# A change to a kernel

A Trainium2 kernel in raw Bass. Each change is traced through the code before it is run; then its result is given, and at the end why.

## The inputs

From the reference program:

~~~python
D_MODEL = 1024
BATCH = 1
SEQ = 512
DEPTH = 2
RET_HEADS = 4
RET_DK = 64
RET_DV = 128
RET_THETA = 10000.0
ATT_HEADS = 4
ATT_DIM = 64
ROPE_THETA = 500000.0
ROPE_DIMS = ATT_DIM // 4
DILATED_BRANCHES = ((128, 1), (512, 4), (2048, 16))
ATT_BLOCK = 128
MLSTM_HEADS = 4
MLSTM_DIM = 64
CONV_WIDTH = 4
CHUNK = 128
MIX_WIDTH = RET_HEADS * RET_DV + ATT_HEADS * ATT_DIM + MLSTM_HEADS * MLSTM_DIM
IN_SPLITS = (RET_HEADS * RET_DK, RET_HEADS * RET_DK, RET_HEADS * RET_DV, RET_HEADS * RET_DV,
             ATT_HEADS * ATT_DIM, ATT_HEADS * ATT_DIM, ATT_HEADS * ATT_DIM,
             MLSTM_HEADS * MLSTM_DIM, MLSTM_HEADS * MLSTM_DIM, MLSTM_HEADS * MLSTM_DIM,
             MLSTM_HEADS * MLSTM_DIM, MLSTM_HEADS, MLSTM_HEADS)
W_IN_COLS = sum(IN_SPLITS)
PEER_HEADS = 8
PEER_NKEYS = 128
PEER_EXPERTS = PEER_NKEYS * PEER_NKEYS
PEER_QDIM = 256
PEER_TOPK = 16
PEER_TOKEN_BLOCK = 128
PLE_DIM = 256
DN_ALPHA = (2 * DEPTH) ** 0.25
LN_EPS = 1e-5
def setup_inputs(seed: int = 0) -> dict:
    key = jax.random.key(seed)
    ks = jax.random.split(key, 24)
    nrm = lambda k, shape, s: jax.random.normal(k, shape, jnp.float32) * s
    mls_q = MLSTM_HEADS * MLSTM_DIM
    b_if = jnp.concatenate([
        nrm(ks[4], (DEPTH, MLSTM_HEADS), 0.1),
        jnp.broadcast_to(jnp.linspace(3.0, 6.0, MLSTM_HEADS), (DEPTH, MLSTM_HEADS)) + nrm(ks[5], (DEPTH, MLSTM_HEADS), 0.1),
    ], axis=-1)
    return {
        "x": nrm(ks[0], (BATCH, SEQ, D_MODEL), 1.0),
        "p": nrm(ks[1], (DEPTH, BATCH, SEQ, PLE_DIM), 1.0),
        "w_in": nrm(ks[2], (DEPTH, D_MODEL, W_IN_COLS), D_MODEL ** -0.5),
        "conv_w": nrm(ks[3], (DEPTH, CONV_WIDTH, 2 * mls_q), CONV_WIDTH ** -0.5),
        "b_if": b_if,
        "ret_norm_g": 1.0 + nrm(ks[6], (DEPTH, RET_HEADS * RET_DV), 0.02),
        "mlstm_norm_g": 1.0 + nrm(ks[7], (DEPTH, mls_q), 0.02),
        "w_out": nrm(ks[8], (DEPTH, MIX_WIDTH, D_MODEL), MIX_WIDTH ** -0.5 * DN_BETA),
        "ln1_g": 1.0 + nrm(ks[9], (DEPTH, D_MODEL), 0.02),
        "ln1_b": nrm(ks[10], (DEPTH, D_MODEL), 0.02),
        "peer_wq": nrm(ks[11], (DEPTH, D_MODEL, PEER_HEADS * PEER_QDIM), D_MODEL ** -0.5),
        "peer_keys": nrm(ks[12], (DEPTH, PEER_HEADS, 2, PEER_NKEYS, PEER_QDIM // 2), (PEER_QDIM // 2) ** -0.5),
        "peer_u": nrm(ks[13], (DEPTH, PEER_EXPERTS, D_MODEL), D_MODEL ** -0.5),
        "peer_v": nrm(ks[14], (DEPTH, PEER_EXPERTS, D_MODEL), DN_BETA),
        "ple_wg": nrm(ks[15], (DEPTH, D_MODEL, D_MODEL), D_MODEL ** -0.5),
        "ple_bg": nrm(ks[16], (DEPTH, D_MODEL), 0.02),
        "ple_wp": nrm(ks[17], (DEPTH, PLE_DIM, D_MODEL), PLE_DIM ** -0.5 * DN_BETA),
        "ln2_g": 1.0 + nrm(ks[18], (DEPTH, D_MODEL), 0.02),
        "ln2_b": nrm(ks[19], (DEPTH, D_MODEL), 0.02),
    }
def setup_inputs(seed=0):
    import zlib
    import numpy as np
    out = dict(_drawn_inputs(seed))
    spreads = {}
    factors = {'mlstm_norm_g': 3.024, 'ple_bg': 7.134, 'ret_norm_g': 2.677}
    for name, (base, spread) in spreads.items():
        noise = np.random.default_rng([zlib.crc32(name.encode()), seed]).standard_normal(out[name].shape)
        drawn = base * np.exp(spread * noise) if base else spread * noise
        out[name] = __import__('jax').numpy.asarray(drawn.astype(out[name].dtype))
    for name, factor in factors.items():
        out[name] = (out[name] * factor).astype(out[name].dtype)
    return out
~~~

## The kernel

This version passes the check below. Parts that the changes do not touch are left out, as marked.

~~~python
import math
from contextlib import ExitStack
import numpy as np
import concourse.bass as bass
from concourse import mybir
F32 = mybir.dt.float32
U32 = mybir.dt.uint32
ALU = mybir.AluOpType
ACT = mybir.ActivationFunctionType
AX_X = mybir.AxisListType.X
P = 128
DEPTH, SEQ, D = 2, 512, 1024
NB = SEQ // P
KT = D // P
H = 4
DK, DV = 64, 128
AD = 64
ROPE_HALF = AD // 4 // 2
GROUPS = {
    "ret_qk": (0, 512), "ret_v": (512, 512), "ret_g": (1024, 512), "att_qk": (1536, 512),
    "att_v": (2048, 256), "ml_qk": (2304, 512), "ml_vo": (2816, 512),
}
GATE_COL = 3328
W_ORDER = ["ret_qk", "ret_v", "att_qk", "att_v", "ml_qk", "ml_vo", "ret_g"]
PH, NKEYS, QD, TOPK = 8, 128, 256, 16
EXPERTS = NKEYS * NKEYS
# ... lines 27 to 30 left out
LOWEST = -3.0e38
TRI = [(NB - i) * P for i in range(NB)]
TRI_AT = [sum(TRI[:i]) for i in range(NB)]
STRIPS = sum(TRI)
ROWS_AT = [sum((i + 1) * P for i in range(j)) for j in range(NB)]
# ... lines 36 to 43 stand in the diff
       ("att_v", 0), ("ret_pv", 3), ("att_tr", 0), ("att_tr", 1), ("att_v", 1), ("ret_norm", 0),
       ("att_tr", 2), ("att_tr", 3), ("att_v", 2), ("att_v", 3), ("gate_cols", 0),
# ... lines 46 to 62 stand in the diff
def bank_turns():
    used, turns = [0, 0], {}
    for step, i in MIXER_STEPS:
        ring, n = BANKS_OF.get(step, (0, 0))
        for j in range(n):
            turns[step, i, j] = (4 * ring + used[ring] % 4, used[ring] // 4 + 1)
            used[ring] += 1
    return turns
def tables():
    pos = np.arange(SEQ, dtype=np.float32)
    def rope(half, theta):
        inv = np.float32(theta) ** (-np.arange(half, dtype=np.float32) / np.float32(half))
        ang = pos[:, None] * inv[None, :]
# ... lines 76 to 79 left out
    after = col - row
# ... lines 81 to 96 left out
def build(nc, a, out):
    turns = bank_turns()
    keep_w, mixer_w = a["keep"].shape[1], a["mixer"].shape[1]
    with ExitStack() as ctx:
        def sb(name, shape, dt=F32):
            return ctx.enter_context(nc.sbuf_tensor(name, shape, dt))
        def sem(name):
            return ctx.enter_context(nc.semaphore(name))
        keep = sb("keep", [P, keep_w])
        ident, ones, iota16 = keep[:, 0:P], keep[:, P:2 * P], keep[:, 2 * P:2 * P + TOPK]
        x = sb("x", [P, NB, D])
        xT = sb("xT", [P, KT, SEQ])
# ... lines 109 to 111 left out
        layer_row = sb("layer_row", [P, 1])
# ... lines 113 to 124 left out
        def take(n):
            at[0] += n
            assert at[0] <= ARENA, at[0]
            return arena[:, at[0] - n:at[0]]
        WB = KT * 512
# ... lines 130 to 141 left out
        ret_v = take(NB * 512).rearrange("p (b c) -> p b c", b=NB)
# ... lines 143 to 153 left out
        gi, gf, gt, gB = (ret_gate[0:H, n, :] for n in range(4))
# ... lines 155 to 160 left out
        rope_a = take(2 * 8 * 2 * ROPE_HALF).rearrange("p (s c) -> p s c", s=2)
        rot = [probs[0][:, 0:512], probs[1][:, 0:512]]
        rot_b = [probsT[0][:, 0:512], probsT[1][:, 0:512]]
        att_rows4 = [probs[n // 2][:, (n % 2) * 512:(n % 2 + 1) * 512] for n in range(NB)]
        PADW = SEQ + 3
# ... lines 166 to 173 stand in the diff
        diag = take(DR * P).rearrange("p (s c) -> p s c", s=DR)
        pT = take(2 * SEQ).rearrange("p (k t) -> p k t", k=2)
        wp = take(2 * PC).rearrange("p (k c) -> p k c", k=2)
        bg = take(D)
        ple_s = take(NB * PC)
        rest = take(256)
        pairs = take(256)
        pairs2 = take(256)
        onehot = take(2 * TOPK * TOPK)
        top = take(2 * TOPK).rearrange("p (x k) -> p x k", x=2)
        topi_f = take(2 * TOPK).rearrange("p (x k) -> p x k", x=2)
        best = take(TOPK)
        rank_f = take(2 * TOPK).rearrange("p (x k) -> p x k", x=2)
        chosen = take(2 * TOPK).rearrange("p (x k) -> p x k", x=2)
        row_f = take(TOPK)
        neg_best = take(NB)
        gsum = take(NB)
        grec = take(1)
        gexp = take(NB * TOPK).rearrange("p (b k) -> p b k", b=NB)
        dots = take(2 * TOPK).rearrange("p (s k) -> p s k", s=2)
        act_d = take(TOPK)
        wgt = take(2 * TOPK).rearrange("p (s k) -> p s k", s=2)
        topi = sb("topi", [P, 2, TOPK], U32)
        pos = sb("pos", [P, TOPK], U32)
        rank = sb("rank", [P, 2, TOPK], U32)
        rows = sb("rows", [P, NB, TOPK], U32)
        bank = [ctx.enter_context(nc.psum_tensor(f"bank{n}", [P, 512], F32)) for n in range(8)]
        first = sem("layer_sems_first")
        bank_full = [sem(f"bank_full{n}") for n in range(8)]
        bank_free = [sem(f"bank_free{n}") for n in range(8)]
        w_in_sem = [sem(f"w_landed{n}") for n in range(2)]
        tables_in, params_in, gate_w_in = sem("tables_in"), sem("params_in"), sem("gate_w_in")
        pads_clear, vones_set = sem("pads_clear"), sem("vones_set")
        xT_ready = sem("xT_ready")
        rope_terms, rot_rows, att_copied, att_rotated = (sem(n) for n in ("rope_terms", "rot_rows", "att_copied", "att_rotated"))
        ret_qkT_ready, ret_v_ready, att_qkT_ready, att_v_ready = (sem(n) for n in ("ret_qkT_ready", "ret_v_ready", "att_qkT_ready", "att_v_ready"))
        pad_filled, conv_done, ml_qkT_ready, ml_v_ready, ml_o_ready, ml_o_scaled = (sem(n) for n in ("pad_filled", "conv_done", "ml_qkT_ready", "ml_v_ready", "ml_o_ready", "ml_o_scaled"))
        gate_abs, gate_log, gates_ready, gate_cols_ready, gate_exp = (sem(n) for n in ("gate_abs", "gate_log", "gates_ready", "gate_cols_ready", "gate_exp"))
        ret_strip, ret_raw, var_ready, std_ready, ret_normed = (sem(n) for n in ("ret_strip", "ret_raw", "var_ready", "std_ready", "ret_normed"))
        att_masked, att_probs, att_probsT, att_done = (sem(n) for n in ("att_masked", "att_probs", "att_probsT", "att_done"))
        ml_expo, ml_weight, ml_strip, mix_ml = (sem(n) for n in ("ml_expo", "ml_weight", "ml_strip", "mix_ml"))
        ret_silu, mix_ret = sem("ret_silu"), sem("mix_ret")
        mixT_ready, x1_ready, x1T_ready = sem("mixT_ready"), sem("x1_ready"), sem("x1T_ready")
        acc_started = sem("acc_started")
# ... lines 218 to 223 stand in the diff
        arrived = sem("arrived")
        u_in = [sem(f"u_in{n}") for n in range(UR)]
        v_in = [sem(f"v_in{n}") for n in range(VR)]
        layer_done = sem("layer_done")
        passed = sem("passed")
        keep_in, x_in, out_done = sem("keep_in"), sem("x_in"), sem("out_done")
# ... lines 230 to 232 left out
        assert not any(number(s) in layer_range for s in (*u_in, *v_in, layer_done, passed, keep_in, x_in, out_done))
        flat = {n: a[n].rearrange("l r c -> (l r) c") for n in ("w_in", "w_out", "peer_wq", "ple_wg", "ple_wp", "pT")}
        def fill(e, step, i, n=0):
# ... lines 236 to 239 left out
        def filled(step, i, n=0):
            return bank_full[turns[step, i, n][0]]
        def step_done(step, i, n=0):
            b, turn = turns[step, i, n]
            return bank_full[b], turn
        def read(e, step, i, n=0):
# ... lines 246 to 248 left out
        def freed(step, i, n=0):
# ... lines 250 to 314 left out
        def _(e):
            with e.Fori(0, DEPTH) as l:
                for b in range(NB):
                    e.memset(ml_v[:, b, :, AD:AD + 1], 1.0).then_inc(vones_set, 1)
                for step, i in MIXER_STEPS:
                    if step == "ret_qk":
                        if i >= 2:
                            e.wait_ge(*step_done("ret_tr", i - 2))
                        e.wait_ge(rope_terms, i + 1)
                        e.tensor_tensor(rot[i % 2], rot[i % 2], rot_b[i % 2], ALU.add).then_inc(rot_rows, 1)
# ... lines 325 to 328 left out
                    elif step == "ml_vo":
                        e.wait_ge(params_in, 80)
                        e.wait_ge(ml_o_ready, i + 1)
                        e.tensor_tensor(ml_o[:, i, :], ml_o[:, i, :], normg[:, H * DV:], ALU.mult).then_inc(ml_o_scaled, 1)
                    elif step == "ret_g":
                        e.wait_ge(ret_silu, i + 1)
                        e.tensor_tensor(ret_gate[:, i, :], ret_gate[:, i, :], normg[:, 0:H * DV], ALU.mult)
# ... lines 336 to 351 stand in the diff
        def _(e):
            e.wait_ge(keep_in, 16)
            with e.Fori(0, DEPTH) as l:
                gw = flat["w_in"][bass.ds(l * D, D), GATE_COL:GATE_COL + 2 * H]
                e.dma_start(gate_w[:, :, :], gw.rearrange("(k p) c -> p k c", p=P)).then_inc(gate_w_in, 16)
                e.dma_start(gate_b[:, :], a["gate_b"].rearrange("l h c -> (l h) c")[bass.ds(l * H, H), :]).then_inc(gate_w_in, 16)
                e.dma_start(convw.rearrange("p g w -> p (g w)"), a["conv_w"].rearrange("l p c -> (l p) c")[bass.ds(l * P, P), :]).then_inc(gate_w_in, 16)
                for step, i in MIXER_STEPS:
                    if step == "xt" and i % 2 == 0:
# ... lines 361 to 377 stand in the diff
                    elif step == "att_qk":
                        if i == 0:
                            e.wait_ge(*step_done("ret_tr", NB - 1))
                        e.copy(att_rows4[i], read(e, step, i)[:, :]).then_inc(freed(step, i), 1)
                        e.drain()
                        e.sem_inc(att_copied, 1)
                    elif step == "att_v":
                        e.copy(att_v[:, i, :], read(e, step, i)[:, 0:256]).then_inc(freed(step, i), 1)
                        e.drain()
                        e.sem_inc(att_v_ready, 1)
                    elif step == "ret_pv":
                        src = read(e, step, i).rearrange("p (b c) -> p b c", b=NB)
                        e.copy(acc[:, :, i * DV:(i + 1) * DV], src).then_inc(freed(step, i), 1)
                        e.drain()
                        e.sem_inc(ret_raw, 1)
# ... lines 393 to 405 left out
                    elif step == "att_s":
                        for j in range(NB):
                            pr = probs[i % 2][:, ROWS_AT[j]:ROWS_AT[j] + (j + 1) * P]
                            e.wait_ge(att_masked, i * NB + j + 1)
                            e.activation(pr, pr, ACT.Exp, scale=-1.0, bias=nmax[:, i, j:j + 1], accum_out=den[:, i, j:j + 1]).then_inc(att_probs, 1)
                    elif step == "ml_vo":
                        if i == 0:
                            e.wait_ge(vones_set, NB)
                        src = read(e, step, i)
# ... lines 415 to 424 left out
                    elif step == "ret_g":
                        e.activation(ret_gate[:, i, :], read(e, step, i)[:, :], ACT.Silu).then_inc(freed(step, i), 1)
                        e.drain()
                        e.sem_inc(ret_silu, 1)
                    elif step == "ml_norm":
                        e.wait_ge(var_ready, 2)
                        e.sqrt(rstd[:, :], rstd[:, :]).then_inc(std_ready, 1)
                    elif step == "mix_tr" :
                        src = read(e, step, i, 1).rearrange("p (k t) -> p k t", k=4)
                        e.copy(xT[:, 4:8, i * P:(i + 1) * P], src).then_inc(freed(step, i, 1), 1)
                        e.drain()
                        e.sem_inc(mixT_ready, 1)
                    elif step == "out":
                        e.wait_ge(var_ready, 3 + i)
                        e.sqrt(lnr[:, :], lnr[:, :]).then_inc(std_ready, 1)
                    elif step == "x1_tr":
                        for n in range(2):
                            src = read(e, step, i, n).rearrange("p (k t) -> p k t", k=4)
# ... lines 443 to 448 stand in the diff
                    e.drain()
# ... lines 450 to 457 stand in the diff
                for b in range(NB):
                    e.mul(acc[:, b, :], x[:, b, :], ALPHA).then_inc(acc_started, 1)
                def head(h, more):
                    for b in range(NB):
                        n = h * NB + b
                        e.wait_ge(u_free, n * TOPK + (UR + TOPK))
                        e.activation(act_d, dots[:, b % 2, :], ACT.Gelu).then_inc(gelu_done, 1)
                        if more or b == 0:
                            e.wait_ge(chosen_rows, n + NB)
                            choice((b + NB - 1) % NB)
                        if b == 0 and more:
                            e.wait_ge(q_full, h + 2)
                            queries()
                        if not more:
# ... lines 472 to 474 left out
                            for m in range(2):
                                ins = e.activation(ple_s[:, m * 512:(m + 1) * 512], bank[4 + m][:, :], ACT.Sigmoid)
# ... lines 477 to 489 left out
        def _(e):
# ... lines 491 to 508 left out
            def layer_norm(rows_, g, count, done):
# ... lines 510 to 514 left out
                e.tensor_scalar(lnr[:, :], lnmv[:, 1:2], EPS, None, ALU.add).then_inc(var_ready, 1)
# ... lines 516 to 518 left out
                e.tensor_scalar(rows_, rows_, lnmv[:, 0:1], lnr[:, 0:1], ALU.subtract, ALU.mult)
                e.drain()
                e.tensor_tensor(rows_, rows_, ln[:, g, :], ALU.mult)
                e.drain()
                return e.tensor_tensor(done, rows_, ln[:, g + 1, :], ALU.add)
# ... lines 524 to 529 stand in the diff
                        e.drain()
                        e.sem_inc(xT_ready, 1)
                    elif step == "gate":
                        if i == 0:
                            e.wait_ge(gate_w_in, 48)
                        dst = (gi, gf)[i]
                        e.tensor_scalar(dst, read(e, step, i)[0:H, :], gate_b[:, i:i + 1], None, ALU.add).then_inc(freed(step, i), 1)
                        if i == 1:
                            e.drain()
                            e.scalar_tensor_tensor(gt, gf, -1.0, gf, ALU.mult, ALU.max).then_inc(gate_abs, 1)
                    elif step == "ret_qk":
                        if i == 0:
                            e.wait_ge(tables_in, 16)
                        if i >= 2:
                            e.wait_ge(*step_done("ret_tr", i - 2))
                        src = read(e, step, i).rearrange("p (g x c) -> p g x c", g=2 * H, x=2)
                        r, rb = (t[i % 2].rearrange("p (g x c) -> p g x c", g=2 * H, x=2) for t in (rot, rot_b))
                        cos = ret_cos[:, i:i + 1, :].rearrange("p o (x c) -> p o x c", x=2).to_broadcast([P, 2 * H, 2, DK // 2])
                        e.tensor_tensor(r, src, cos, ALU.mult)
                        for half in range(2):
                            sin = ret_sin[:, i:i + 1, half * 32:half * 32 + 32].to_broadcast([P, 2 * H, DK // 2])
                            ins = e.tensor_tensor(rb[:, :, half, :], src[:, :, 1 - half, :], sin, ALU.mult)
# ... lines 552 to 558 stand in the diff
                        e.memset(gt, 1.0)
                        e.drain()
                        e.tensor_tensor_scan(gB, gt, gf, 0.0, ALU.mult, ALU.add)
                        e.drain()
                        e.tensor_tensor(gu, gi, gB, ALU.subtract)
                        e.drain()
                        e.tensor_tensor_scan(gM, gu, gu, 0.0, ALU.max, ALU.max)
                        e.drain()
# ... lines 567 to 573 stand in the diff
                        ta, tb = (rope_a[:, s, :].rearrange("p (g c) -> p g c", g=2 * H) for s in range(2))
                        e.tensor_tensor(ta, rr[:, :, 0:2 * n], att_cos[:, i:i + 1, :].to_broadcast([P, 2 * H, 2 * n]), ALU.mult)
                        for half in range(2):
                            e.tensor_tensor(tb[:, :, half * n:half * n + n], rr[:, :, (1 - half) * n:(2 - half) * n],
                                            att_sin[:, i:i + 1, half * n:half * n + n].to_broadcast([P, 2 * H, n]), ALU.mult)
                        e.drain()
                        e.tensor_tensor(rr[:, :, 0:2 * n], ta, tb, ALU.add).then_inc(att_rotated, 1)
                        e.drain()
                    elif step == "ret_s":
                        if i >= 2:
                            e.wait_ge(*step_done("ret_pv", i - 2))
                        for j in range(NB):
                            st = strips[i % 2][:, TRI_AT[j]:TRI_AT[j] + TRI[j]]
                            src = read(e, step, i, j)
                            e.tensor_tensor(st, src[:, 0:TRI[j]], decay[:, i, 0:TRI[j]], ALU.mult).then_inc(freed(step, i, j), 1)
                        e.drain()
                        e.sem_inc(ret_strip, 1)
                    elif step == "att_tr":
                        src = read(e, step, i).rearrange("p (g t) -> p g t", g=4)
# ... lines 593 to 600 left out
                    elif step == "gate_cols":
                        src = read(e, step, i)[:, 0:2 * NB * H].rearrange("p (x b h) -> p x b h", x=2, b=NB)
# ... lines 603 to 658 left out
                    elif step == "ml_pv":
                        src = read(e, step, i)[:, 0:NB * (AD + 1)].rearrange("p (b c) -> p b c", b=NB)
# ... lines 661 to 671 left out
                        e.tensor_tensor(acc[:, :, c:c + AD], src[:, :, 0:AD], mden.unsqueeze(2).to_broadcast([P, NB, AD]), ALU.mult).then_inc(freed(step, i), 1)
                        e.drain()
                    elif step == "ml_norm":
# ... lines 675 to 678 left out
                        for b in range(NB):
                            e.tensor_tensor(acc[:, b, c:], acc[:, b, c:], ml_o[:, b, :], ALU.mult).then_inc(mix_ml, 1)
                    elif step == "mix_tr":
                        src = read(e, step, i, 0).rearrange("p (k t) -> p k t", k=4)
                        e.tensor_copy(xT[:, 0:4, i * P:(i + 1) * P], src).then_inc(freed(step, i, 0), 1)
                        e.drain()
                        e.sem_inc(mixT_ready, 1)
                    elif step == "out":
# ... lines 687 to 751 stand in the diff
                        ins = e.tensor_tensor(v[:, m * 512:(m + 1) * 512], v[:, m * 512:(m + 1) * 512], bank[2 * (b % 2) + m][:, :], ALU.add)
                    ins.then_inc(y_added, 1)
                    e.drain()
# ... lines 755 to 765 stand in the diff
                            if b > 0 or add_first:
                                e.wait_ge(v_free, n * TOPK + VR)
                            e.sem_inc(held, 1)
                            choose(c)
# ... lines 770 to 773 left out
                        e.scalar_tensor_tensor(wgt[:, b % 2, :], act_d, grec[:, 0:1], gexp[:, b, :], ALU.mult, ALU.mult).then_inc(wgt_ready, 1)
                        e.drain()
                        if b > 0 or add_first:
                            e.wait_ge(v_free, n * TOPK + VR)
                            add_y(n, (b + NB - 1) % NB)
                        if not more:
                            e.wait_ge(ple_gate, b + 1)
                            for m in range(2):
                                v = ple_s[:, m * 512:(m + 1) * 512]
                                e.tensor_tensor(v, v, bank[6 + m][:, :], ALU.mult)
                            e.drain()
# ... lines 785 to 797 stand in the diff
                e.drain()
                end_layer(e, l)
        @block.tensor
        def _(e):
            e.wait_ge(keep_in, 16)
            e.wait_ge(x_in, 16)
            def project(step, i, w):
# ... lines 805 to 810 stand in the diff
                ins.then_inc(filled(step, i), 1)
            def transposes(step, i, n, srcs):
                ps = fill(e, step, i, n)
                for m, src in enumerate(srcs):
                    ins = e.transpose(ps[:, m * P:(m + 1) * P], src, ident)
                ins.then_inc(filled(step, i, n), 1)
            def half(t, g, h, lo, hi):
# ... lines 818 to 830 stand in the diff
                        ins.then_inc(filled(step, i), 1)
                    elif step in ("ret_qk", "ret_v", "att_qk", "att_v", "ml_vo", "ret_g"):
                        project(step, i, GROUPS[step][1])
                    elif step == "ml_qk":
                        wt, landed, count = weight(step)
                        if i == 0:
                            e.wait_ge(landed, count)
                        ps = fill(e, step, i)
                        for k in range(KT):
                            ins = e.matmul(ps[:, :], wt[:, k, i * P:(i + 1) * P], xT[:, k, :], start=(k == 0), stop=(k == KT - 1))
                        ins.then_inc(filled(step, i), 1)
                    elif step == "ret_tr":
# ... lines 843 to 852 left out
                    elif step == "ret_pv":
# ... lines 854 to 856 left out
                        for j in range(NB):
                            for s in range(j + 1):
                                st = strips[i % 2][:, TRI_AT[s] + (j - s) * P:TRI_AT[s] + (j - s + 1) * P]
                                ins = e.matmul(ps[:, j * DV:(j + 1) * DV], st, ret_v[:, s, i * DV:(i + 1) * DV], start=(s == 0), stop=(s == j))
# ... lines 861 to 894 left out
                    elif step == "ml_pv":
# ... lines 896 to 899 left out
                        for j in range(NB):
                            for s in range(j + 1):
                                st = strips[i % 2][:, TRI_AT[s] + (j - s) * P:TRI_AT[s] + (j - s + 1) * P]
                                ins = e.matmul(ps[:, j * w:(j + 1) * w], st, ml_v[:, s, i, :], start=(s == 0), stop=(s == j))
# ... lines 904 to 910 left out
                    elif step == "out":
                        e.wait_ge(mixT_ready, 2 * i + 2)
                        for n in range(2):
                            ps = fill(e, step, i, n)
                            for k in range(KT):
                                wt, landed, count = out_weight(k // 4)
                                if i == 0 and n == 0 and k % 4 == 0:
                                    e.wait_ge(landed, count)
                                ins = e.matmul(ps[:, :], xT[:, k, i * P:(i + 1) * P], wt[:, k % 4, n * 512:(n + 1) * 512], start=(k == 0), stop=(k == KT - 1))
                            ins.then_inc(filled(step, i, n), 1)
                    elif step == "x1_tr":
# ... lines 922 to 949 stand in the diff
                        if not more:
                            e.wait_ge(ple_in, 16 * (2 + 2 * (b + 1)))
                            if b == 0:
                                e.wait_ge(chosen_rows, PH * NB)
                            else:
                                e.wait_ge(ple_added, b)
                            for t in range(NB):
                                g = bank[4 + t // 2][:, (t % 2) * PC:(t % 2 + 1) * PC]
                                for k in range(KT):
                                    e.matmul(g, xT[:, k, t * P:(t + 1) * P], wq[:, k, :], start=(k == 0), stop=False)
                                e.matmul(g, ones[0:1, :], bg[0:1, b * PC:(b + 1) * PC], start=False, stop=True)
                                v = bank[6 + t // 2][:, (t % 2) * PC:(t % 2 + 1) * PC]
                                for k in range(2):
                                    ins = e.matmul(v, pT[:, k, t * P:(t + 1) * P], wp[:, k, :], start=(k == 0), stop=(k == 1))
                            ins.then_inc(ple_full, 1)
                        if not (first_head and b < 2):
                            e.wait_ge(y_added, h * NB + (b - 1)) if first_head or b > 0 else e.wait_ge(y_added, h * NB - 1)
                        for k in range(TOPK):
# ... lines 968 to 977 stand in the diff
                                score(c)
                head(0, True, first_head=True)
                with e.Fori(1, PH - 1) as h:
                    head(h, True)
                head(PH - 1, False)
# ... lines 983 to 1014 left out
~~~

## The check

Each version is built for the chip and then run in the instruction-level simulator with its race detector on. The run must end, and the outputs must be finite and agree with the reference within bounds. A version can fail by a data race, a semaphore race, a deadlock, NaN or inf, wrong values, a read of memory that it has not written, or a refusal by the build. The simulator fills memory that was never written with NaN and refuses most reads of bytes that still belong to an earlier tile.

## Change 1, to the kernel above

~~~diff
--- before.py
+++ after.py
@@ -36,8 +36,7 @@
 UR, VR, DR = 8, TOPK, 4
 PC = D // NB
 MIXER_STEPS = (
-    [("xt", k) for k in range(KT)] + [("gate", 0), ("gate", 1)]
-    + [("ret_qk", b) for b in range(NB)]
+    [("xt", k) for k in range(KT)] + [("ret_qk", b) for b in range(NB)] + [("gate", 0), ("gate", 1)]
     + [s for b in range(NB) for s in (("ret_v", b), ("ret_tr", b))]
     + [("att_qk", 0), ("ret_s", 0), ("att_qk", 1), ("ret_pv", 0), ("ret_s", 1), ("att_qk", 2),
        ("ret_pv", 1), ("ret_s", 2), ("att_qk", 3), ("ret_pv", 2), ("ret_s", 3),
@@ -46,17 +45,17 @@
        ("ml_qk", 0), ("att_s", 0), ("ml_qk", 1), ("att_tp", 0), ("att_s", 1),
        ("ml_qk", 2), ("att_pv", 0), ("att_tp", 1), ("att_s", 2),
        ("ml_qk", 3), ("att_pv", 1), ("att_tp", 2), ("att_s", 3),
-       ("ml_vo", 0), ("att_pv", 2), ("att_tp", 3), ("ml_vo", 1), ("att_pv", 3),
-       ("ml_vo", 2), ("ml_vo", 3), ("ml_s", 0),
-       ("ret_g", 0), ("ml_pv", 0), ("ml_s", 1), ("ret_g", 1), ("ml_pv", 1), ("ml_s", 2),
-       ("ret_g", 2), ("ml_pv", 2), ("ml_s", 3), ("ret_g", 3), ("ml_pv", 3), ("ml_norm", 0)]
+       ("ml_vo", 0), ("att_pv", 2), ("att_tp", 3), ("ml_vo", 1), ("att_pv", 3), ("ml_s", 0),
+       ("ml_vo", 2), ("ml_vo", 3), ("ml_pv", 0), ("ml_s", 1),
+       ("ret_g", 0), ("ml_pv", 1), ("ml_s", 2), ("ret_g", 1), ("ml_pv", 2), ("ml_s", 3),
+       ("ret_g", 2), ("ml_pv", 3), ("ml_norm", 0), ("ret_g", 3)]
     + [("mix_tr", b) for b in range(NB)]
-    + [("out", 0), ("out", 1), ("x1_tr", 0), ("out", 2), ("x1_tr", 1), ("out", 3), ("x1_tr", 2),
-       ("x1_tr", 3)]
+    + [("out", 0), ("out", 1), ("x1_tr", 0), ("first_q", 0), ("out", 2), ("x1_tr", 1), ("first_q", 1),
+       ("out", 3), ("x1_tr", 2), ("first_q", 2), ("x1_tr", 3), ("first_q", 3)]
 )
 BANKS_OF = {
     "xt": (0, 1), "gate": (0, 1), "ret_qk": (0, 1), "ret_v": (0, 1), "att_qk": (0, 1), "att_v": (0, 1),
-    "ml_qk": (0, 1), "ml_vo": (0, 1), "ret_g": (0, 1), "mix_tr": (0, 2), "out": (0, 2), "x1_tr": (1, 2),
+    "ml_qk": (0, 1), "ml_vo": (0, 1), "ret_g": (0, 1), "mix_tr": (0, 2), "out": (0, 2), "x1_tr": (0, 2),
     "ret_tr": (1, 1), "ret_s": (1, NB), "ret_pv": (1, 1), "att_tr": (1, 1), "att_s": (1, NB),
     "att_tp": (1, NB), "att_pv": (1, 1), "gate_cols": (1, 1), "ml_s": (1, NB + 1), "ml_pv": (1, 1),
 }
@@ -166,8 +165,12 @@
         pads = [strips[n // 2][:, (n % 2) * PADW:(n % 2 + 1) * PADW] for n in range(4)]
         mixer_words = at[0]
         at[0] = 0
-        urow = take(UR * D).rearrange("p (s d) -> p s d", s=UR)
-        vrow = take(VR * D).rearrange("p (s d) -> p s d", s=VR)
+        VLATE = 2 * WB // D
+        vlate = take(VLATE * D).rearrange("p (s d) -> p s d", s=VLATE)
+        vearly = take((VR - VLATE) * D).rearrange("p (s d) -> p s d", s=VR - VLATE)
+        vrow = [vearly[:, s, :] for s in range(VR - VLATE)] + [vlate[:, s, :] for s in range(VLATE)]
+        uring = take(UR * D).rearrange("p (s d) -> p s d", s=UR)
+        urow = [uring[:, s, :] for s in range(UR)]
         wq = take(KT * QD).rearrange("p (k c) -> p k c", k=KT)
         keys = take(2 * NKEYS).rearrange("p (x n) -> p x n", x=2)
         qT = take(2 * SEQ).rearrange("p (x t) -> p x t", x=2)
@@ -218,6 +221,7 @@
         wq_in, keys_in, ple_in = sem("wq_in"), sem("keys_in"), sem("ple_in")
         q_full, q_ready, scored, chosen_rows, gexp_ready = (sem(n) for n in ("q_full", "q_ready", "scored", "chosen_rows", "gexp_ready"))
         u_free, v_free = sem("u_free"), sem("v_free")
+        first_q_full, first_q_ready = sem("first_q_full"), sem("first_q_ready")
         gelu_done, wgt_ready, diag_ready, y_added = (sem(n) for n in ("gelu_done", "wgt_ready", "diag_ready", "y_added"))
         ple_full, ple_gate, ple_added = sem("ple_full"), sem("ple_gate"), sem("ple_added")
         held = sem("held")
@@ -336,16 +340,27 @@
                         e.drain()
                         e.wait_ge(ret_normed, 1)
                         e.tensor_tensor(acc[:, i, 0:H * DV], acc[:, i, 0:H * DV], ret_gate[:, i, :], ALU.mult).then_inc(mix_ret, 1)
-                def gathers(h):
+                def gather(table, ring, landed, free, h, b, ks):
+                    for k in ks:
+                        e.wait_ge(free, h * (NB * TOPK) + (b * TOPK + k + 1))
+                        e.sem_inc(held, 1)
+                        s = k % len(ring)
+                        e.indirect_dma_start(ring[s], None, table, bass.IndirectOffsetOnAxis(ap=rows[:, b, k:k + 1], axis=0)).then_inc(landed[s], 16)
+                U = (a["peer_u"], urow, u_in, u_free)
+                V = (a["peer_v"], vrow, v_in, v_free)
+                def gathers(h, first_head=False):
                     for b in range(NB):
                         e.wait_ge(chosen_rows, h * NB + (b + 1))
-                        for table, ring, n_ring, landed, free in ((a["peer_u"], urow, UR, u_in, u_free), (a["peer_v"], vrow, VR, v_in, v_free)):
-                            for k in range(TOPK):
-                                e.wait_ge(free, h * (NB * TOPK) + (b * TOPK + k + 1))
-                                e.sem_inc(held, 1)
-                                s = k % n_ring
-                                e.indirect_dma_start(ring[:, s, :], None, table, bass.IndirectOffsetOnAxis(ap=rows[:, b, k:k + 1], axis=0)).then_inc(landed[s], 16)
-                with e.Fori(0, PH) as h:
+                        if first_head and b == 0:
+                            gather(*U, h, b, range(UR))
+                            gather(*V, h, b, range(VR - VLATE))
+                            gather(*U, h, b, range(UR, TOPK))
+                            gather(*V, h, b, range(VR - VLATE, TOPK))
+                        else:
+                            gather(*U, h, b, range(TOPK))
+                            gather(*V, h, b, range(TOPK))
+                gathers(0, first_head=True)
+                with e.Fori(1, PH) as h:
                     gathers(h)
                 end_layer(e, l, lead=True)
         @block.scalar
@@ -361,17 +376,17 @@
                         e.copy(xT[:, i, :], read(e, step, i)[:, :]).then_inc(freed(step, i), 1)
                         e.drain()
                         e.sem_inc(xT_ready, 1)
-                    elif step == "ret_qk" and i == 0:
-                        e.wait_ge(gate_abs, 1)
-                        e.activation(gt, gt, ACT.Exp, scale=-1.0)
-                        e.drain()
-                        e.activation(gt, gt, ACT.Ln, bias=1.0).then_inc(gate_log, 1)
                     elif step == "ret_tr":
                         src = read(e, step, i).rearrange("p (g t) -> p g t", g=4)
                         e.copy(ret_qkT[:, :, i * P:(i + 1) * P], src).then_inc(freed(step, i), 1)
                         e.drain()
                         e.sem_inc(ret_qkT_ready, 1)
                     elif step == "ret_v":
+                        if i == 1:
+                            e.wait_ge(gate_abs, 1)
+                            e.activation(gt, gt, ACT.Exp, scale=-1.0)
+                            e.drain()
+                            e.activation(gt, gt, ACT.Ln, bias=1.0).then_inc(gate_log, 1)
                         e.copy(ret_v[:, i, :], read(e, step, i)[:, :]).then_inc(freed(step, i), 1)
                         e.drain()
                         e.sem_inc(ret_v_ready, 1)
@@ -443,6 +458,10 @@
                             e.copy(xT[:, 4 * n:4 * n + 4, i * P:(i + 1) * P], src).then_inc(freed(step, i, n), 1)
                         e.drain()
                         e.sem_inc(x1T_ready, 1)
+                    elif step == "first_q":
+                        e.wait_ge(first_q_full, i + 1)
+                        src = bank[4 + i % 2][:, 0:2 * P].rearrange("p (x t) -> p x t", x=2)
+                        e.copy(qT[:, :, i * P:(i + 1) * P], src).then_inc(first_q_ready, 1)
                 def queries():
                     for n in range(2):
                         e.copy(qT[:, n, :], bank[4 + n][:, :])
@@ -450,8 +469,6 @@
                     e.sem_inc(q_ready, 1)
                 def choice(b):
                     e.activation(gexp[:, b, :], gexp[:, b, :], ACT.Exp, bias=neg_best[:, b:b + 1], accum_out=gsum[:, b:b + 1]).then_inc(gexp_ready, 1)
-                e.wait_ge(q_full, 1)
-                queries()
                 for b in range(NB - 1):
                     e.wait_ge(chosen_rows, b + 1)
                     choice(b)
@@ -524,6 +541,61 @@
             e.memset(layer_row[:, :], 0.0)
             e.drain()
             with e.Fori(0, DEPTH) as l:
+                def choose(b):
+                    sc = bank[6 + b % 2][:, (b // 2) * 256:(b // 2) * 256 + 256].rearrange("p (x n) -> p x n", x=2)
+                    for s in range(2):
+                        r = rest[:, s * NKEYS:(s + 1) * NKEYS]
+                        e.max(top[:, s, 0:8], sc[:, s, :])
+                        e.drain()
+                        e.max_index(topi[:, s, 0:8], top[:, s, 0:8], sc[:, s, :])
+                        e.match_replace(r, top[:, s, 0:8], sc[:, s, :], LOWEST)
+                        e.drain()
+                        e.max(top[:, s, 8:16], r)
+                        e.drain()
+                        e.max_index(topi[:, s, 8:16], top[:, s, 8:16], r)
+                    e.drain()
+                    pr = pairs.rearrange("p (i j) -> p i j", i=TOPK)
+                    e.tensor_tensor(pr, top[:, 0, :].unsqueeze(2).to_broadcast([P, TOPK, TOPK]),
+                                    top[:, 1:2, :].to_broadcast([P, TOPK, TOPK]), ALU.add)
+                    e.tensor_copy(topi_f, topi[:, :, :])
+                    e.drain()
+                    e.max(best[:, 0:8], pairs)
+                    e.drain()
+                    e.max_index(pos[:, 0:8], best[:, 0:8], pairs)
+                    e.match_replace(pairs2, best[:, 0:8], pairs, LOWEST)
+                    e.drain()
+                    e.max(best[:, 8:16], pairs2)
+                    e.drain()
+                    e.max_index(pos[:, 8:16], best[:, 8:16], pairs2)
+                    e.tensor_copy(gexp[:, b, :], best)
+                    e.tensor_scalar(neg_best[:, b:b + 1], best[:, 0:1], -1.0, None, ALU.mult)
+                    e.drain()
+                    e.tensor_scalar(rank[:, 0, :], pos[:, :], 4, None, ALU.logical_shift_right)
+                    e.tensor_scalar(rank[:, 1, :], pos[:, :], 15, None, ALU.bitwise_and)
+                    e.drain()
+                    e.tensor_copy(rank_f, rank[:, :, :])
+                    e.drain()
+                    oh = onehot.rearrange("p (x k r) -> p x k r", x=2, k=TOPK)
+                    it = iota16.unsqueeze(1).to_broadcast([P, TOPK, TOPK])
+                    for s in range(2):
+                        e.tensor_tensor(oh[:, s], rank_f[:, s, :].unsqueeze(2).to_broadcast([P, TOPK, TOPK]), it, ALU.is_equal)
+                    e.drain()
+                    for s in range(2):
+                        e.tensor_tensor(oh[:, s], oh[:, s], topi_f[:, s:s + 1, :].to_broadcast([P, TOPK, TOPK]), ALU.mult)
+                    e.drain()
+                    e.tensor_reduce(chosen, oh, AX_X, ALU.add)
+                    e.drain()
+                    e.scalar_tensor_tensor(row_f, chosen[:, 0, :], float(NKEYS), chosen[:, 1, :], ALU.mult, ALU.add)
+                    e.drain()
+                    e.tensor_scalar(rows[:, b, :], row_f, layer_row[:, 0:1], None, ALU.add).then_inc(chosen_rows, 1)
+                    e.drain()
+                def dot_products(h, b):
+                    n = h * NB + b
+                    for k in range(TOPK):
+                        s = k % UR
+                        e.wait_ge(u_in[s], (l * (PH * NB) + n) * (16 * TOPK // UR) + 16 * (k // UR + 1))
+                        e.tensor_tensor_reduce(urow[s], urow[s], x[:, b, :], 1.0, 0.0, ALU.mult, ALU.add, dots[:, b % 2, k:k + 1]).then_inc(u_free, 1)
+                    e.drain()
                 for step, i in MIXER_STEPS:
                     if step == "xt" and i % 2 == 1:
                         e.tensor_copy(xT[:, i, :], read(e, step, i)[:, :]).then_inc(freed(step, i), 1)
@@ -552,7 +624,7 @@
                         ins.then_inc(freed(step, i), 1)
                         e.drain()
                         e.sem_inc(rope_terms, 1)
-                    elif step == "ret_v" and i == 0:
+                    elif step == "att_qk" and i == 0:
                         e.wait_ge(gate_log, 1)
                         e.scalar_tensor_tensor(gf, gf, 0.0, gt, ALU.min, ALU.subtract)
                         e.drain()
@@ -567,7 +639,7 @@
                         e.tensor_tensor(gB, gB, gM, ALU.add)
                         e.drain()
                         e.sem_inc(gates_ready, 1)
-                    elif step == "att_qk":
+                    if step == "att_qk":
                         e.wait_ge(att_copied, i + 1)
                         rr = att_rows4[i].rearrange("p (g c) -> p g c", g=2 * H)
                         n = ROPE_HALF
@@ -687,65 +759,19 @@
                         if i == 0:
                             e.wait_ge(params_in, 80)
                             e.wait_ge(x_in, 16)
+                        if i == NB - 1:
+                            dot_products(0, 0)
                         for n in range(2):
                             v = x[:, i, n * 512:(n + 1) * 512]
                             e.scalar_tensor_tensor(v, v, ALPHA, read(e, step, i, n)[:, :], ALU.mult, ALU.add).then_inc(freed(step, i, n), 1)
                         e.drain()
                         layer_norm(x[:, i, :], 0, 3 + i, x[:, i, :]).then_inc(x1_ready, 1)
                         e.drain()
-                def choose(b):
-                    sc = bank[6 + b // 2][:, (b % 2) * 256:(b % 2) * 256 + 256].rearrange("p (x n) -> p x n", x=2)
-                    for s in range(2):
-                        r = rest[:, s * NKEYS:(s + 1) * NKEYS]
-                        e.max(top[:, s, 0:8], sc[:, s, :])
-                        e.drain()
-                        e.max_index(topi[:, s, 0:8], top[:, s, 0:8], sc[:, s, :])
-                        e.match_replace(r, top[:, s, 0:8], sc[:, s, :], LOWEST)
-                        e.drain()
-                        e.max(top[:, s, 8:16], r)
-                        e.drain()
-                        e.max_index(topi[:, s, 8:16], top[:, s, 8:16], r)
-                    e.drain()
-                    pr = pairs.rearrange("p (i j) -> p i j", i=TOPK)
-                    e.tensor_tensor(pr, top[:, 0, :].unsqueeze(2).to_broadcast([P, TOPK, TOPK]),
-                                    top[:, 1:2, :].to_broadcast([P, TOPK, TOPK]), ALU.add)
-                    e.tensor_copy(topi_f, topi[:, :, :])
-                    e.drain()
-                    e.max(best[:, 0:8], pairs)
-                    e.drain()
-                    e.max_index(pos[:, 0:8], best[:, 0:8], pairs)
-                    e.match_replace(pairs2, best[:, 0:8], pairs, LOWEST)
-                    e.drain()
-                    e.max(best[:, 8:16], pairs2)
-                    e.drain()
-                    e.max_index(pos[:, 8:16], best[:, 8:16], pairs2)
-                    e.tensor_copy(gexp[:, b, :], best)
-                    e.tensor_scalar(neg_best[:, b:b + 1], best[:, 0:1], -1.0, None, ALU.mult)
-                    e.drain()
-                    e.tensor_scalar(rank[:, 0, :], pos[:, :], 4, None, ALU.logical_shift_right)
-                    e.tensor_scalar(rank[:, 1, :], pos[:, :], 15, None, ALU.bitwise_and)
-                    e.drain()
-                    e.tensor_copy(rank_f, rank[:, :, :])
-                    e.drain()
-                    oh = onehot.rearrange("p (x k r) -> p x k r", x=2, k=TOPK)
-                    it = iota16.unsqueeze(1).to_broadcast([P, TOPK, TOPK])
-                    for s in range(2):
-                        e.tensor_tensor(oh[:, s], rank_f[:, s, :].unsqueeze(2).to_broadcast([P, TOPK, TOPK]), it, ALU.is_equal)
-                    e.drain()
-                    for s in range(2):
-                        e.tensor_tensor(oh[:, s], oh[:, s], topi_f[:, s:s + 1, :].to_broadcast([P, TOPK, TOPK]), ALU.mult)
-                    e.drain()
-                    e.tensor_reduce(chosen, oh, AX_X, ALU.add)
-                    e.drain()
-                    e.scalar_tensor_tensor(row_f, chosen[:, 0, :], float(NKEYS), chosen[:, 1, :], ALU.mult, ALU.add)
-                    e.drain()
-                    e.tensor_scalar(rows[:, b, :], row_f, layer_row[:, 0:1], None, ALU.add).then_inc(chosen_rows, 1)
-                    e.drain()
-                for b in range(NB - 1):
-                    e.wait_ge(scored, NB)
-                    choose(b)
-                e.sem_inc(u_free, UR)
-                e.wait_ge(acc_started, NB)
+                    elif step == "first_q" and i < NB - 1:
+                        if i == 0:
+                            e.sem_inc(u_free, UR)
+                        e.wait_ge(scored, i + 1)
+                        choose(i)
                 def add_y(n, b):
                     v = acc[:, b, :]
                     for m in range(2):
@@ -755,11 +781,8 @@
                 def head(h, more, add_first=True):
                     for b in range(NB):
                         n = h * NB + b
-                        for k in range(TOPK):
-                            s = k % UR
-                            e.wait_ge(u_in[s], (l * (PH * NB) + n) * (16 * TOPK // UR) + 16 * (k // UR + 1))
-                            e.tensor_tensor_reduce(urow[:, s, :], urow[:, s, :], x[:, b, :], 1.0, 0.0, ALU.mult, ALU.add, dots[:, b % 2, k:k + 1]).then_inc(u_free, 1)
-                        e.drain()
+                        if b > 0 or add_first:
+                            dot_products(h, b)
                         if more or b == 0:
                             c = (b + NB - 1) % NB
                             e.wait_ge(scored, h * NB + (NB if b == 0 else 2 * NB))
@@ -785,13 +808,15 @@
                             v = acc[:, :, b * PC:(b + 1) * PC]
                             e.tensor_tensor(v, v, ple_s.rearrange("p (b c) -> p b c", b=NB), ALU.add).then_inc(ple_added, 1)
                             e.drain()
+                e.wait_ge(acc_started, NB)
                 head(0, True, add_first=False)
                 with e.Fori(1, PH - 1) as h:
                     head(h, True)
                 head(PH - 1, False)
-                e.wait_ge(v_free, PH * NB * TOPK + VR)
-                add_y(PH * NB, NB - 1)
                 for b in range(NB):
+                    if b == NB - 1:
+                        e.wait_ge(v_free, PH * NB * TOPK + VR)
+                        add_y(PH * NB, b)
                     layer_norm(acc[:, b, :], 2, 2 + NB + b + 1, x[:, b, :])
                     e.drain()
                 e.tensor_scalar(layer_row[:, :], layer_row[:, :], float(EXPERTS), None, ALU.add)
@@ -805,6 +830,8 @@
                 wt, landed, count = weight(step)
                 if i == 0:
                     e.wait_ge(landed, count)
+                if (step, i) == ("ret_qk", 0):
+                    e.wait_ge(xT_ready, KT)
                 ps = fill(e, step, i)
                 for k in range(KT):
                     ins = e.matmul(ps[:, 0:w], xT[:, k, i * P:(i + 1) * P], wt[:, k, :], start=(k == 0), stop=(k == KT - 1))
@@ -818,13 +845,22 @@
                 r = (h % 2) * 64
                 return t[r:r + 64, g + h // 2, lo:hi]
             with e.Fori(0, DEPTH) as l:
+                def query():
+                    for n in range(2):
+                        for k in range(KT):
+                            ins = e.matmul(bank[4 + n][:, :], wq[:, k, n * P:(n + 1) * P], xT[:, k, :], start=(k == 0), stop=(k == KT - 1))
+                    ins.then_inc(q_full, 1)
+                def score(b):
+                    for s in range(2):
+                        c = (b // 2) * 256 + s * NKEYS
+                        ins = e.matmul(bank[6 + b % 2][:, c:c + NKEYS], qT[:, s, b * P:(b + 1) * P], keys[:, s, :], start=True, stop=True)
+                    ins.then_inc(scored, 1)
                 for step, i in MIXER_STEPS:
                     if step == "xt":
                         transposes(step, i, 0, [x[:, b, i * P:(i + 1) * P] for b in range(NB)])
                     elif step == "gate":
                         if i == 0:
                             e.wait_ge(gate_w_in, 48)
-                            e.wait_ge(xT_ready, KT)
                         ps = fill(e, step, i)
                         for k in range(KT):
                             ins = e.matmul(ps[0:H, :], gate_w[:, k, i * H:(i + 1) * H], xT[:, k, :], start=(k == 0), stop=(k == KT - 1))
@@ -922,28 +958,34 @@
                         e.wait_ge(x1_ready, i + 1)
                         for n in range(2):
                             transposes(step, i, n, [x[:, i, (4 * n + m) * P:(4 * n + m + 1) * P] for m in range(4)])
-                def query():
-                    for n in range(2):
-                        for k in range(KT):
-                            ins = e.matmul(bank[4 + n][:, :], wq[:, k, n * P:(n + 1) * P], xT[:, k, :], start=(k == 0), stop=(k == KT - 1))
-                    ins.then_inc(q_full, 1)
-                def score(b):
-                    for s in range(2):
-                        c = (b % 2) * 256 + s * NKEYS
-                        ins = e.matmul(bank[6 + b // 2][:, c:c + NKEYS], qT[:, s, b * P:(b + 1) * P], keys[:, s, :], start=True, stop=True)
-                    ins.then_inc(scored, 1)
-                e.wait_ge(x1T_ready, NB)
-                e.wait_ge(wq_in, 16)
-                query()
-                e.wait_ge(keys_in, 16)
-                e.wait_ge(q_ready, 1)
-                for b in range(NB):
-                    score(b)
-                e.sem_inc(v_free, VR)
+                        if i == NB - 2:
+                            e.drain()
+                            e.sem_inc(v_free, VLATE)
+                    elif step == "first_q":
+                        e.wait_ge(x1T_ready, i + 1)
+                        if i == 0:
+                            e.sem_inc(v_free, VR - VLATE)
+                            e.wait_ge(wq_in, 16)
+                        if i >= 2:
+                            e.wait_ge(first_q_ready, i - 1)
+                        for n in range(2):
+                            for k in range(KT):
+                                ins = e.matmul(bank[4 + i % 2][:, n * P:(n + 1) * P], wq[:, k, n * P:(n + 1) * P], xT[:, k, i * P:(i + 1) * P], start=(k == 0), stop=(k == KT - 1))
+                        ins.then_inc(first_q_full, 1)
+                        if i == NB - 1:
+                            e.drain()
+                            e.sem_inc(q_full, 1)
+                        e.wait_ge(first_q_ready, i + 1)
+                        if i == 0:
+                            e.wait_ge(keys_in, 16)
+                        if i >= 2:
+                            e.wait_ge(chosen_rows, i - 1)
+                        score(i)
                 def head(h, more, first_head=False):
                     if more:
                         e.wait_ge(wq_in, h * 16 + 32)
-                        e.wait_ge(q_ready, h + 1)
+                        if not first_head:
+                            e.wait_ge(q_ready, h)
                         query()
                     for b in range(NB):
                         n = h * NB + b
@@ -968,10 +1010,10 @@
                             e.wait_ge(v_in[k], (l * (PH * NB) + n) * 16 + 16)
                             e.wait_ge(diag_ready, n * TOPK + (k + 1))
                             for m in range(2):
-                                ins = e.matmul(bank[2 * (b % 2) + m][:, :], diag[:, k % DR, :], vrow[:, k, m * 512:(m + 1) * 512], start=(k == 0), stop=(k == TOPK - 1))
+                                ins = e.matmul(bank[2 * (b % 2) + m][:, :], diag[:, k % DR, :], vrow[k][:, m * 512:(m + 1) * 512], start=(k == 0), stop=(k == TOPK - 1))
                             ins.then_inc(v_free, 1)
                         if b == 0 and more:
-                            e.wait_ge(q_ready, h + 2)
+                            e.wait_ge(q_ready, h + 1)
                             e.wait_ge(keys_in, h * 16 + 32)
                             e.wait_ge(chosen_rows, h * NB + NB)
                             for c in range(NB):
~~~

### Trace

1. The diff, hunk by hunk.
- `MIXER_STEPS`: `gate` 0/1 move behind the four `ret_qk`; `ml_s` moves earlier, `ret_g` later; `first_q` 0..3 are added.
- `BANKS_OF`: `x1_tr` goes from ring 1 (banks 4-7) to ring 0 (banks 0-3).
- Arena: `vlate`, `vearly`, `uring` replace `urow`, `vrow`; the lists index slots.
- Semaphores `first_q_full`, `first_q_ready`.
- GpSimd: `gather` helper; head 0, block 0 splits U and V into early and late slots.
- Scalar: the gate Exp/Ln moves from `ret_qk` 0 to `ret_v` 1; a `first_q` copy from bank 4/5; the first `queries()` goes.
- Vector: `choose` moves ahead of the step loop and `dot_products` becomes a helper; score banks become `6 + b % 2`; the gate scan moves to `att_qk` 0; `dot_products(0, 0)` enters `out` 3; the last `add_y` moves.
- Tensor: the `xT_ready` wait moves to `ret_qk` 0; `first_q` queries and scores; `v_free` split; `q_ready` counts drop by one; `vrow[k]`.

2. Arena. WB = 8*512 = 4096 words, so VLATE = 8192/1024 = 8. `vlate` is words 0-8191, `vearly` 8192-16383, `uring` 16384-24575. The old pair also ended at 8192 + 16384 = 24576, so `wq` and everything behind it keep their offsets. No growth.

3. `q_ready` counts. Head 0 calls `query()` without a wait; banks 4 and 5 were last read by the `first_q` 2 and 3 copies, and `e.wait_ge(first_q_ready, i + 1)` at i = 3 needs 4 increments. Head 0's `queries()` raises `q_ready` to 1, matched by `h + 1`; head 1's query waits for 1, and head 6 for 6. This closes.

4. Score banks. `score(2)` writes bank 6 columns 256-511 while `choose(0)` might read bank 6. The tensor engine waits `chosen_rows >= 1` at i = 2 and `>= 2` at i = 3, so both first readers are done. The Trainium skill (PSUM) says that different columns of a bank still collide, so this wait is needed, and it is there.

5. Early gathers. U 0-7 need `u_free` 8, given by Vector at `first_q` 0. V 0-7 need `v_free` 8, given by the tensor engine at `first_q` 0. U 8-15 need 9..16 and come from `dot_products(0, 0)`. V 8-15 need 9..16, given at `x1_tr` 2 after `out` 3 and a drain. Could `out` 3 on Vector wait for late V rows? No: U 8-15 are issued before V 8-15. The wait for `wq_in` 16 depends on sync lines left out.

6. Now the front of the step list, where ring turns shift. `bank_turns` gives ring 0 bank `used % 4`. Before the change: `xt` 0-7 take banks 0-3 twice; `gate` 0, 1 take banks 0, 1; `ret_qk` 0..3 take 2, 3, 0, 1; `ret_v` 0 takes bank 2, last held by `ret_qk` 0; `ret_v` 1 takes bank 3, last held by `ret_qk` 1.
After the change: `xt` takes 0-3 twice (turns 1, 2); `ret_qk` 0..3 take banks 0, 1, 2, 3 (turn 3); `gate` 0, 1 take banks 0, 1 (turn 4); `ret_v` 0 takes bank 2 (turn 4). The previous holder of bank 2 is now `ret_qk` 2.

7. Does the reader of `ret_qk` 2 depend on something behind `ret_v` 0? Vector at `ret_qk` runs
`if i >= 2: e.wait_ge(*step_done("ret_tr", i - 2))`
before `src = read(e, step, i)` and before `ins.then_inc(freed(step, i), 1)`. For i = 2 this waits for `ret_tr` 0. Ring 1's first use is `ret_tr` 0, so the wait is `bank_full4 >= 1`. That increment belongs to the tensor engine at step `ret_tr` 0.

8. Tensor order: `ret_qk` 0, 1, 2, 3, `gate` 0, `gate` 1, `ret_v` 0, `ret_tr` 0. `ret_qk` 0-3 fill banks 0-3 once the `xt` copies have freed them. `gate` 0 refills bank 0 after Vector frees `ret_qk` 0; `gate` 1 refills bank 1 after `ret_qk` 1. `ret_v` 0 goes through `project`, whose `ps = fill(e, step, i)` takes bank 2, turn 4. The body of `fill` is left out, but `bank_free`, `freed` and the turn numbers exist for its wait that the previous turn was freed. Bank 2, turn 3 is freed only by Vector's `ret_qk` 2.

9. The cycle: tensor at `ret_v` 0 waits for bank 2 to be freed; Vector at `ret_qk` 2 waits for `ret_tr` 0; `ret_tr` 0 stands behind `ret_v` 0 in the tensor queue. Can another engine break it? GpSimd at `ret_qk` 2 has the same `ret_tr` 0 wait and frees no bank there. Scalar's first step after `xt` is `ret_v` 0, which has nothing to read. The tensor engine's PSUM writes land in issue order by the Trainium skill (PSUM), and nothing lets `ret_tr` 0 pass a blocked wait.

10. Does the old order avoid it by the same arithmetic? There `ret_v` 0 needs only `ret_qk` 0 freed, which has no `ret_tr` wait; `ret_tr` 0 then follows and releases `ret_qk` 2. `ret_v` 1 needs bank 3 from `ret_qk` 1, also free. So the passing order is consistent with the wait, and the new order rotates the ring by two.

11. Remaining places, briefly. Scalar at `ret_v` 1 waits `gate_abs`, from Vector `gate` 1, which would be fine if reached. Vector at `att_qk` 0 waits `gate_log`, from that step. `x1_tr` in ring 0 is ordered before head 0's use of banks 0-3 by `x1T_ready` 4. At the end, `add_y` for block 3 still precedes its own `layer_norm`, and blocks 0-2 were added earlier.

12. Weighing: the late phases close on their printed lines, save the unseen sync waits. The cycle of step 9 is met first, in layer 0 just behind the `xt` steps, on every schedule, since each link is program order or a printed wait, plus the ring's free wait. Were `fill` not waiting, bank 2 would be overwritten unread, but the turn scheme exists to prevent that. The forecast is a deadlock.

Verdict before the run: it deadlocks (chance of passing: 3 in 100).

### Result

The version deadlocked.

~~~text
DeadlockException: Deadlock detected!
simulate(): machine quiescent with 41 timeline(s) still parked — deadlock:
  core 0 I-1806: parked on SemWait { wait: SyncWait { sync_type: semaphore, id: 103, ant_name: Some("bank_full2"), wait_mode: sem_ge_imm, wait_value: Some(4), wait_reg: None }, receive_overhead_ns: 8 }
  core 0 I-2621: parked on SemWait { wait: SyncWait { sync_type: semaphore, id: 105, ant_name: Some("bank_full4"), wait_mode: sem_ge_imm, wait_value: Some(1), wait_reg: None }, receive_overhead_ns: 11 }
  core 0 I-271: parked on SemWait { wait: SyncWait { sync_type: semaphore, id: 105, ant_name: Some("bank_full4"), wait_mode: sem_ge_imm, wait_value: Some(1), wait_reg: None }, receive_overhead_ns: 8 }
  core 0 I-4718: parked on SemWait { wait: SyncWait { sync_type: semaphore, id: 111, ant_name: Some("bank_free2"), wait_mode: sem_ge_imm, wait_value: Some(3), wait_reg: None }, receive_overhead_ns: 29 }
[cut]
~~~

## Trying a fix

Steps 6 to 9 of the trace found this fault. Tensor's `ret_v` 0 needs `bank_free2` at 3, while Vector and GpSimd at `ret_qk` 2 wait for `bank_full4` at 1; the `bank_full2` wait at 4 is the starved reader of `ret_v` 0. `ret_tr` must precede `ret_v`.

~~~diff
--- before.py
+++ after.py
@@ -38,5 +38,5 @@
 MIXER_STEPS = (
     [("xt", k) for k in range(KT)] + [("ret_qk", b) for b in range(NB)] + [("gate", 0), ("gate", 1)]
-    + [s for b in range(NB) for s in (("ret_v", b), ("ret_tr", b))]
+    + [s for b in range(NB) for s in (("ret_tr", b), ("ret_v", b))]
     + [("att_qk", 0), ("ret_s", 0), ("att_qk", 1), ("ret_pv", 0), ("ret_s", 1), ("att_qk", 2),
        ("ret_pv", 1), ("ret_s", 2), ("att_qk", 3), ("ret_pv", 2), ("ret_s", 3),
~~~

`ret_tr` 0 now releases `ret_qk` 2 before `ret_v` 0 needs bank 2, and `ret_tr` 1 releases `ret_qk` 3 before `ret_v` 1 needs bank 3. `ret_v` 2 and 3 need only the gate reads. Ring turns stay as they are, and Scalar reaches its `gate_abs` wait after `ret_tr` 1 is filled. The risk is a hidden second fault, chiefly in left-out sync waits for `wq_in` and `keys_in`. Chance of passing: 79 in 100.

The patched version passed the check.

The pass confirms the cure: `ret_tr` 0 and 1 now precede the `ret_v` steps that refill banks 2 and 3; the patched version was not run on a chip. "`ret_tr` must precede `ret_v`" holds for those two only: `ret_v` 2 and 3 refill gate banks, whose Vector reads stand behind `ret_qk` 3 and so need `ret_tr` 1, but not `ret_tr` 2 or 3. The patch gives up `ret_v` issued ahead of `ret_tr`. By the same count, the gate pair between `ret_qk` 1 and 2 would also break the cycle (not run). The left-out sync waits were named only as a risk.

## Why change 1 failed

The rule comes from the code: one in-order stream may not wait on work that its own later step releases, even when the wait passes through another engine's reader. Before the change, bank 2 was last held by `ret_qk` 0, and bank 3 by `ret_qk` 1, whose Vector readers have no `ret_tr` wait. A chip should hang too: the Trainium skill on hangs lists unsatisfiable semaphore waits as a cause (not run).

The trace in hindsight. The forecast was right. Steps 6 to 9 decided it, and the recount agrees: `ret_v` 0 is the fifteenth ring-0 use, so 14 % 4 = bank 2 and 14 // 4 + 1 = turn 4. Step 8 rested on the left-out body of `fill`; the printed wait of 3 on `bank_free2` settles it. Step 3 is loose where it says that head 0 calls `query()` without a wait: only the `q_ready` wait is skipped, and `e.wait_ge(wq_in, h * 16 + 32)` still stands before it. Step 5's sync waits for `wq_in` were left out, and the failing run stopped too early to test the late phases; the patched version, which shares them, passed the check.

To carry over. When steps are reordered in a list that also assigns PSUM banks by a running count, recompute each bank's previous holder, and check that neither its reader nor anything ahead of that reader on the reader's engine waits, directly or through another engine, for work issued after the refill on the engine that refills the bank.
